# A change to a kernel

A Trainium2 kernel in raw Bass. Each change is traced through the code before it is run; then its result is given, and at the end why.

## The inputs

From the reference program:

~~~python
D_MODEL = 1024
BATCH = 1
SEQ = 1024
DEPTH = 1
PLE_DIM = 256
EPS = 1e-6
HG_HEADS = 4
HG_DK = 128
HG_DV = 128
HG_WIDTH = HG_HEADS * HG_DK
HG_CHUNK = 64
RET_HEADS = 4
RET_DK = 128
RET_DV = 256
RET_QK_WIDTH = RET_HEADS * RET_DK
RET_V_WIDTH = RET_HEADS * RET_DV
RET_CHUNK = 128
ROPE_BASE = 10000.0
IN_SPLITS = [HG_WIDTH, HG_WIDTH, HG_WIDTH, HG_WIDTH,
             RET_QK_WIDTH, RET_QK_WIDTH, RET_V_WIDTH, RET_V_WIDTH,
             D_MODEL, D_MODEL]
IN_TOTAL = sum(IN_SPLITS)
N_GROUPS = 4
EXPERTS_PER_GROUP = 8
N_EXPERTS = N_GROUPS * EXPERTS_PER_GROUP
TOP_K_IN_GROUP = 2
D_EXPERT = 256
kernel_name = 'hybrid_hgrn2_retention_hmoe_block'
_drawn_inputs = setup_inputs
def setup_inputs(seed: int = 0) -> dict:
    key = jax.random.key(seed)
    ks = jax.random.split(key, 24)
    f32 = jnp.float32
    def nrm(k, shape, fan):
        return jax.random.normal(k, shape, f32) * (fan ** -0.5)
    def gain(k, shape):
        return 1.0 + 0.02 * jax.random.normal(k, shape, f32)
    return {
        'x': jax.random.normal(ks[0], (BATCH, SEQ, D_MODEL), f32),
        'p': jax.random.normal(ks[1], (DEPTH, BATCH, SEQ, PLE_DIM), f32),
        'mix_norm': gain(ks[2], (DEPTH, D_MODEL)),
        'w_in': nrm(ks[3], (DEPTH, D_MODEL, IN_TOTAL), D_MODEL),
        'hg_lb_logits': 0.5 * jax.random.normal(ks[4], (DEPTH + 1, HG_WIDTH), f32),
        'hg_norm': gain(ks[5], (DEPTH, HG_DV)),
        'ret_norm': gain(ks[6], (DEPTH, RET_DV)),
        'w_branch_a': nrm(ks[7], (DEPTH, HG_WIDTH, D_MODEL), HG_WIDTH),
        'w_branch_b': nrm(ks[8], (DEPTH, RET_V_WIDTH, D_MODEL), RET_V_WIDTH),
        'w_out': nrm(ks[9], (DEPTH, D_MODEL, D_MODEL), D_MODEL),
        'ffn_norm': gain(ks[10], (DEPTH, D_MODEL)),
        'w_router_group': nrm(ks[11], (DEPTH, D_MODEL, N_GROUPS), D_MODEL),
        'b_router_group': 0.01 * jax.random.normal(ks[12], (DEPTH, N_GROUPS), f32),
        'w_router_expert': nrm(ks[13], (DEPTH, D_MODEL, N_EXPERTS), D_MODEL),
        'b_router_expert': 0.01 * jax.random.normal(ks[14], (DEPTH, N_EXPERTS), f32),
        'w_expert_gate': nrm(ks[15], (DEPTH, N_EXPERTS, D_MODEL, D_EXPERT), D_MODEL),
        'w_expert_up': nrm(ks[16], (DEPTH, N_EXPERTS, D_MODEL, D_EXPERT), D_MODEL),
        'w_expert_down': nrm(ks[17], (DEPTH, N_EXPERTS, D_EXPERT, D_MODEL), D_EXPERT),
        'ple_norm': gain(ks[18], (DEPTH, D_MODEL)),
        'w_ple_gate': nrm(ks[19], (DEPTH, D_MODEL, D_MODEL), D_MODEL),
        'w_ple_proj': nrm(ks[20], (DEPTH, PLE_DIM, D_MODEL), PLE_DIM),
        'final_norm': gain(ks[21], (D_MODEL,)),
    }
def setup_inputs(seed=0):
    import zlib
    import numpy as np
    out = dict(_drawn_inputs(seed))
    spreads = {}
    factors = {'hg_norm': 10.97,
     'ret_norm': 11.892,
     'b_router_group': 6.343,
     'b_router_expert': 14.468,
     'ple_norm': 64.0,
     'final_norm': 7.563,
     'ffn_norm': 3.167}
    for name, (base, spread) in spreads.items():
        noise = np.random.default_rng([zlib.crc32(name.encode()), seed]).standard_normal(out[name].shape)
        drawn = base * np.exp(spread * noise) if base else spread * noise
        out[name] = __import__('jax').numpy.asarray(drawn.astype(out[name].dtype))
    for name, factor in factors.items():
        out[name] = (out[name] * factor).astype(out[name].dtype)
    return out
~~~

## The kernel

This version passes the check below. Parts that the changes do not touch are left out, as marked.

~~~python
from contextlib import ExitStack
import numpy as np
import concourse.bass as bass
import concourse.mybir as mybir
F32 = mybir.dt.float32
F32R = mybir.dt.float32r
I32 = mybir.dt.int32
ALU = mybir.AluOpType
ACT = mybir.ActivationFunctionType
AX = mybir.AxisListType
P = 128
S = 1024
D = 1024
KT = D // P
# ... lines 15 to 34 left out
GROUPS, PER_GROUP = 4, 8
EXPERTS = GROUPS * PER_GROUP
DE = 256
PAIRS = 2 * S
OVER = (PAIRS - 1) // P
COLS = EXPERTS + OVER
LEVELS = [32, 16, 8, 4, 2, 1]
XS, YS = 4, 2
FAR = 1 << 20
CHUNK = 2048
CHUNKS = 3 * EXPERTS
FINALS = 6
# ... lines 47 to 53 stand in the diff
        self.eng, self.sem, self.base, self.n = eng, sem, base, 0
    def add(self, ins):
        ins.then_inc(self.sem, 1)
        self.n += 1
        return self.n
    def wait(self, n=None):
        self.eng.wait_ge(self.sem, self.base + (self.n if n is None else n))
    def link(self, ins):
        self.add(ins)
        self.wait()
def over(eng, n, body):
    body(0)
    if n > 2:
        with eng.Fori(1, n - 1) as i:
# ... lines 68 to 70 left out
def at(i, n):
    return isinstance(i, int) and i == n
# ... lines 73 to 96 left out
    def sem(self, name):
        self.sems.append(self.nc.alloc_semaphore(f"{self.stage}_{name}"))
        return self.sems[-1]
# ... lines 100 to 108 left out
class Ring:
# ... lines 110 to 130 left out
    def split_hi(self, act, i, u, kt=KT):
        act.wait_ge(self.loaded[u], 16 * i + 16)
        if not first(i):
            act.wait_ge(self.used, self.per * (2 * i - 1 + u))
        self.nc.scalar.copy(self.hi[:, u, 0:kt], self.raw[:, u, 0:kt]).then_inc(self.hi_ok, 1)
    def split_lo(self, dve, i, u, kt=KT):
        dve.wait_ge(self.hi_ok, 2 * i + u + 1)
        self.nc.vector.tensor_tensor(self.lo[:, u, 0:kt], self.raw[:, u, 0:kt],
                                     self.hi[:, u, 0:kt].bitcast(F32), ALU.subtract).then_inc(self.lo_ok, 1)
def normalised_values(nc, dram, kept):
    W, BLOCKS, QUARTERS = 512, (HI, RV, RV + 512), 4
    KQ = KT // QUARTERS
    with Memory(nc, "vals") as m:
# ... lines 144 to 167 left out
        def store_before(eng, g):
            if g >= 4:
                eng.wait_ge(stored[g % 2], (g - 4) // 2 + 1)
# ... lines 171 to 197 left out
        def _(act):
            def weights(b, n):
# ... lines 200 to 202 left out
                nc.scalar.copy(w_hi[:, b % 2, quarter(n), :], w_raw[:, b % 2, quarter(n), :]).then_inc(w_hi_ok, 1)
# ... lines 204 to 212 left out
            def high(t):
                for half in range(2):
                    act.wait_ge(turned_ok, 2 * t + half + 1)
                    ks = slice(4 * half, 4 * half + 4)
                    nc.scalar.copy(hT_hi[:, ks, t * P:(t + 1) * P], turned[:, t % 2, ks, :]).then_inc(hT_hi_ok, 1)
            def store(b, t):
                act.wait_ge(full, group(b, t) + 1)
                col = b * W
                nc.scalar.copy(values[:, t, col:col + W], sums[:, group(b, t) % 4, :]).then_inc(stored[0], 1)
# ... lines 222 to 241 left out
            for u in range(2):
                act.wait_ge(kept["asked"]["hgrn"][u], 16)
                nc.scalar.copy(ring_hi[:, u], ring_raw[:, u]).then_inc(kept["hgrn_split"][0], 1)
# ... lines 245 to 304 left out
        def _(pe):
# ... lines 306 to 313 left out
            def products(b, t):
# ... lines 315 to 330 left out
            for t in range(TT):
                products(0, t)
                if t + 2 < TT:
                    turn(t + 2)
            for b in (1, 2):
                for t in range(TT):
                    products(b, t)
def first_weights(dram, stage):
    w_in = dram["w_in"].rearrange("(k p) c -> p k c", p=P)
    cols = {"hgrn": (HF, HQ), "reten": (RQ + P, RK + P), "gate": (HGATE, HGATE + P), "merge": (GA, GB)}[stage]
# ... lines 341 to 343 left out
    for half in halves:
        cols = slice(half * HALF, (half + 1) * HALF)
# ... lines 346 to 350 left out
def hgrn_heads(nc, dram, kept):
# ... lines 352 to 354 left out
    with Memory(nc, "hgrn") as m:
# ... lines 356 to 410 left out
        def _(act):
# ... lines 412 to 431 left out
            def retention_hi(u):
                act.wait_ge(kept["asked"]["reten"][u], 16)
                act.wait_ge(projected, 2 * HG_HEADS + u + 1)
                nc.scalar.copy(ring.hi[:, u], ring.raw[:, u]).then_inc(kept["reten_split"][0], 1)
            gates_z(0)
            ring.split_hi(act, 1, 0)
            gates_q(0)
            ring.split_hi(act, 1, 1)
            for i in range(HG_HEADS):
                if i + 1 < HG_HEADS:
                    gates_z(i + 1)
                if i + 2 <= HG_HEADS:
                    ring.split_hi(act, i + 2, 0)
                if i + 1 == HG_HEADS:
                    retention_hi(0)
                for half in range(2):
                    act.wait_ge(k_turned, 2 * i + half + 1)
                    nc.scalar.copy(k_tok[:, 4 * half:4 * half + 4, :], turned[half][:]).then_inc(k_tok_ok, 1)
                if i + 1 < HG_HEADS:
                    gates_q(i + 1)
                if i + 2 <= HG_HEADS:
                    ring.split_hi(act, i + 2, 1)
                if i + 1 == HG_HEADS:
                    retention_hi(1)
                for half in range(2):
                    act.wait_ge(out_ok, 2 * i + half + 1)
                    nc.scalar.copy(values[:, 4 * half:4 * half + 4, i * HG_DV:(i + 1) * HG_DV],
                                   outs(i, half)).then_inc(out_stored, 1)
        @block.vector
        def _(dve):
# ... lines 462 to 523 left out
            ring.split_lo(dve, 1, 0)
            queries(0)
            for i in range(HG_HEADS):
# ... lines 527 to 531 left out
                ring.split_lo(dve, i + 1, 1)
# ... lines 533 to 537 left out
                if i + 2 <= HG_HEADS:
                    ring.split_lo(dve, i + 2, 0)
# ... lines 540 to 546 left out
        def _(pe):
# ... lines 548 to 569 left out
            def pair(i, n):
# ... lines 571 to 575 left out
                elif n == 1:
# ... lines 577 to 646 left out
def retention_heads(nc, dram, kept):
    NC = TT
    with Memory(nc, "reten") as m:
# ... lines 650 to 698 left out
        def _(act):
            def copies(i, u):
# ... lines 701 to 704 left out
                nc.scalar.copy(raw[:, u, :], sums[:, u].rearrange("p a b -> p (a b)")).then_inc(copied, 1)
# ... lines 706 to 708 left out
            def head(i):
# ... lines 710 to 715 left out
                for u in range(2):
                    if i + 1 < RET_HEADS:
                        copies(i + 1, u)
                    if i + 2 < RET_HEADS:
                        ring.split_hi(act, i + 1, u)
                for g in range(4):
                    act.wait_ge(out_ok, 4 * i + g + 1)
                    nc.scalar.copy(values[:, 2 * g:2 * g + 2, HG_W + i * RET_DV:HG_W + (i + 1) * RET_DV],
# ... lines 724 to 727 left out
        def _(dve):
# ... lines 729 to 742 left out
            def head(i):
# ... lines 744 to 763 left out
                if i + 2 < RET_HEADS:
                    ring.split_lo(dve, i + 1, 0)
# ... lines 766 to 770 left out
                if i + 2 < RET_HEADS:
                    ring.split_lo(dve, i + 1, 1)
# ... lines 773 to 851 left out
def gate_heads(nc, dram, kept):
# ... lines 853 to 855 left out
    with Memory(nc, "gate") as m:
# ... lines 857 to 875 left out
        def over_pairs(eng, body):
            for i in range(HG_PAIRS):
                body(i)
            with eng.Fori(HG_PAIRS, NJ // 2 - 1) as i:
# ... lines 880 to 894 left out
        def _(act):
            ring.split_hi(act, 0, 0)
            ring.split_hi(act, 0, 1)
# ... lines 898 to 906 left out
            def pair(i):
                for u in range(2):
# ... lines 909 to 914 left out
                    if not at(i, NJ // 2 - 1):
                        ring.split_hi(act, i + 1, u)
                    act.wait_ge(y_ok, t + 1)
                    nc.scalar.copy(y_hi[:, :, bass.ds(t * P, P)],
# ... lines 919 to 921 left out
        def _(dve):
            ring.split_lo(dve, 0, 0)
            ring.split_lo(dve, 0, 1)
# ... lines 925 to 949 left out
            def pair(i):
                for u in range(2):
                    t = 2 * i + u
                    if not at(i, NJ // 2 - 1):
                        ring.split_lo(dve, i + 1, u)
# ... lines 955 to 990 left out
    def at(self, name, kib, shape, dt=F32):
        return self.nc.alloc_sbuf_tensor_at(f"two_{name}", shape, dt, offset=self.start + int(kib * 1024))
    def pair(self, name, kib, shape):
        return self.at(name + "_raw", kib, shape), self.at(name + "_lo", kib, shape, F32R)
class ExpertRing:
    def __init__(self, nc, m, board):
        self.nc = nc
        self.slots = [board.pair(f"chunk{n}", kib, [P, CHUNK]) for n, kib in enumerate(RAW_AT)]
        self.his = [board.at(f"hi{n}", kib, [P, CHUNK], F32R) for n, kib in enumerate(HI_AT)]
# ... lines 1000 to 1002 left out
    def place_of(e, part):
        if part < 2:
            return part if e == 0 else 3 * e - 1 + part
        return 3 * e + 4 if e < EXPERTS - 1 else 3 * e + 2
    @staticmethod
    def chunk_at(n):
        if n >= CHUNKS:
            return n
        for e in range(max(0, n // 3 - 2), min(EXPERTS, n // 3 + 2)):
# ... lines 1012 to 1019 left out
    def high(self, n):
        return self.his[n % HI_SLOTS]
# ... lines 1022 to 1026 left out
    def wait_landed(self, eng, n):
        eng.wait_ge(self.landed[n % SLOTS], 16 * (n // SLOTS) + 16)
    def split_hi(self, act, n):
        self.wait_landed(act, n)
        if n >= HI_SLOTS:
            act.wait_ge(self.used, n - HI_SLOTS + 1)
        self.nc.scalar.copy(self.high(n)[:], self.raw(n)[:]).then_inc(self.hi_ok, 1)
    def split_lo(self, dve, n):
        dve.wait_ge(self.hi_ok, n + 1)
        self.nc.vector.tensor_tensor(self.low(n)[:], self.raw(n)[:], self.high(n)[:].bitcast(F32),
                                     ALU.subtract).then_inc(self.lo_ok, 1)
def second_part(nc, dram, kept, out):
    KA, KB = HG_W // P, RET_V // P
    R = GROUPS + EXPERTS
    T, G, E, N = TT, GROUPS, EXPERTS, PER_GROUP
# ... lines 1042 to 1044 left out
    with Memory(nc, "two") as m:
        board = Board(nc, kept["start"])
        ident = kept["ident"]
        m.sb("room", [P, int(ROOM * 256)])
        banks = m.ps("banks", [P, 8, HALF])
        def banks_at(first_bank, n):
            return banks[:, first_bank:first_bank + n, :].rearrange("p a b -> p (a b)")
# ... lines 1052 to 1080 left out
        either, since = board.at("either", 145.8125, [P, T, E]), board.at("since", 146.8125, [P, T - 1, E])
# ... lines 1082 to 1095 left out
        dst, tok = board.at("dst", 203.78125, [P, E], I32), board.at("tok", 203.90625, [P, E], I32)
# ... lines 1097 to 1114 left out
        slots_mm, slots_ok = m.sem("slots_mm"), m.sem("slots_ok")
        chunks = ExpertRing(nc, m, board)
        x = board.at("x", 0, [P, XS, D])
        xT_hi, xT_lo = zip(*((board.at(f"xT_hi{u}", 16 + 8 * u, [P, KT, P], F32R),
                              board.at(f"xT_lo{u}", 20 + 8 * u, [P, KT, P], F32R)) for u in range(2)))
        y = board.at("y", 32, [P, YS, D])
        y_last = board.at("y_last", 0, [P, 1, D])
        silu = board.at("silu", 40, [P, 2, DE])
# ... lines 1123 to 1129 stand in the diff
        hT_hi_ok, hT_lo_ok, y_ok = m.sem("hT_hi_ok"), m.sem("hT_lo_ok"), m.sem("y_ok")
        owner_ok, over_placed, over_slots_mm = m.sem("owner_ok"), m.sem("over_placed"), m.sem("over_slots_mm")
        over_slots_ok = m.sem("over_slots_ok")
        o = {n: m.sem("over_" + n) for n in ("w_in", "gathered", "x_turned", "w_hi", "w_lo", "xT_hi", "xT_lo", "gu", "silu",
                                             "h", "h_turned", "hT_hi", "hT_lo", "y", "scattered")}
        over_rows = board.at("over_rows", HI_AT[3], [P, 2 * T, P])
        over_prod = board.at("over_prod", 4, [P, 2, T, E])
# ... lines 1137 to 1143 left out
        f_hi = [board.at(f"f_hi{n}", kib, [P, 2, D], F32R) for n, kib in
                enumerate((8, RAW_AT[91 % SLOTS], RAW_AT[92 % SLOTS], HI_AT[0], HI_AT[1], HI_AT[2]))]
        f_raw, f_lo = zip(*((chunks.raw(CHUNKS + n)[:].rearrange("p (k d) -> p k d", k=2),
                             chunks.low(CHUNKS + n)[:].rearrange("p (k d) -> p k d", k=2)) for n in range(FINALS)))
        r = board.at("r", 16, [P, 2, 2, D])
        t_hi = board.at("t_hi", RAW_AT[93 % SLOTS], [P, 2, KT, P], F32R)
        t_lo = board.at("t_lo", RAW_AT[94 % SLOTS], [P, 2, KT, P], F32R)
        res = board.at("res", RAW_AT[95 % SLOTS], [P, 2, D])
# ... lines 1152 to 1158 stand in the diff
        summed3, mean3, rooted3, rstd3 = (m.sem(n) for n in ("summed3", "mean3", "rooted3", "rstd3"))
        gate_mm, proj_mm, gate_ok, mixed = (m.sem(n) for n in ("gate_mm", "proj_mm", "gate_ok", "mixed"))
        summed4, mean4, rooted4, rstd4, res_ok = (m.sem(n) for n in ("summed4", "mean4", "rooted4", "rstd4", "res_ok"))
        half_down, last_y, rows_first, proj_kept = (m.sem(n) for n in ("half_down", "last_y", "rows_first", "proj_kept"))
        scaled_by, last_gain, last_part, last_stored = (m.sem(n) for n in ("scaled_by", "last_gain", "last_part", "last_stored"))
        LAST_PARTS = [(slice(0, HALF), 2, 6, 0), (slice(HALF, HALF + 256), 3, 7, 0), (slice(HALF + 256, D), 4, 7, 256)]
        marks = {}
# ... lines 1166 to 1178 stand in the diff
        def further(eng, n, before, body, after=None):
            with eng.If(n > 0):
                if before is not None:
                    before()
                with eng.Fori(0, OVER) as j:
                    with eng.If(n > j):
                        body(j)
                if after is not None:
                    after()
        @block.vector
        def _(dve):
            V = nc.vector
            def gated_by(c, n, half=None):
                part = sig[:, n] if half is None else sig[:, n, half * HALF:(half + 1) * HALF]
                sums = banks_at(4 + 2 * n, 2) if half is None else banks[:, 4 + 2 * n + half, :]
                dve.wait_ge(multiplied, products(c, 2 + n, 1 if half is None else half))
# ... lines 1195 to 1203 left out
            ring.split_lo(dve, 0, 0)
            def tile(c):
                for n in range(1, 4):
                    ring.split_lo(dve, *slot(c, n), kt=kts[n])
                gated_by(c, 0)
                ring.split_lo(dve, *slot(c + 1, 0))
# ... lines 1210 to 1215 left out
            for n in range(1, 4):
                ring.split_lo(dve, *slot(last, n), kt=kts[n])
# ... lines 1218 to 1345 left out
            evict(8 + t)
            gained_row(t, 1)
            statistics(t)
            place_ranks(4, 6, 2)
            logit(t)
            choose_group(6, 8)
            choose_experts(6, 8)
# ... lines 1353 to 1358 stand in the diff
            link(V.scalar_tensor_tensor(out=dst[:], in0=banks[:, 4, 0:E], scalar=-1.0, in1=empty[:],
                                        op0=ALU.add, op1=ALU.add))
            V.tensor_scalar(tok[:], dst[:], FAR | (S - 1), None, ALU.bitwise_and).then_inc(slots_ok, 1)
            link(V.tensor_copy(count[:], banks[:, 5, 0:E]))
            def x_lo(e):
                dve.wait_ge(xT_hi_ok, e + 1)
                V.tensor_tensor(xT_lo[e % 2][:].rearrange("p k t -> p (k t)"), banks_at(0, 2),
# ... lines 1366 to 1388 left out
            def owners():
                link(V.tensor_copy(cnt_i[:], count[:]))
                link(V.tensor_scalar(cnt_j[:], cnt_i[:], P - 1, None, ALU.add))
                link(V.tensor_scalar(cnt_i[:], cnt_j[:], 7, None, ALU.arith_shift_right))
                link(V.tensor_copy(more[:], cnt_i[:]))
                link(V.tensor_scalar(more[:], more[:], -1.0, 0.0, ALU.add, ALU.max))
                link(V.tensor_tensor_scan(incl[:], count_ones[:], more[:], 0.0, ALU.mult, ALU.add))
                link(V.tensor_tensor(excl[:], incl[:], more[:], ALU.subtract))
# ... lines 1397 to 1420 stand in the diff
                    mm = V.tensor_tensor(f_lo[n][:, k], f_raw[n][:, k], f_hi[n][:, k].bitcast(F32), ALU.subtract)
                else:
                    mm = V.scalar_tensor_tensor(out=f_lo[n][:, k], in0=f_raw[n][:, k],
                                                scalar=ple_gain[:, 2 * (n - 2) + k:2 * (n - 2) + k + 1],
                                                in1=f_hi[n][:, k].bitcast(F32), op0=ALU.mult, op1=ALU.subtract)
                mm.then_inc(f_lo_ok, 1)
            f_split(0, 0)
            h_lo(EXPERTS - 1)
            f_split(0, 1)
            f_split(1, 0)
            f_split(1, 1)
            e = EXPERTS - 1
            dve.wait_ge(chunks.used, CHUNKS)
            V.tensor_copy(y_last[:, 0, HALF:D], banks[:, 1, :]).then_inc(last_y, 1)
            for k in range(2):
                f_split(2, k)
            def over_place():
# ... lines 1438 to 1445 left out
                marks["owners"] = v.n
# ... lines 1447 to 1468 left out
            def spill(j):
# ... lines 1470 to 1474 left out
                V.tensor_tensor(xT_lo[0][:].rearrange("p k t -> p (k t)"), banks_at(0, 2),
# ... lines 1476 to 1478 left out
                dve.wait_ge(o["hT_hi"], j + 1)
                V.tensor_tensor(hT_lo[:, 0], banks[:, 4, 0:DE].rearrange("p (k t) -> p k t", k=KD),
                                hT_hi[:, 0].bitcast(F32), ALU.subtract).then_inc(o["hT_lo"], 1)
            further(dve, more_tiles, over_place, spill)
            def add_experts(t):
                u = t % 2
                if t == 0:
# ... lines 1486 to 1493 stand in the diff
                        cols = slice(half * HALF, (half + 1) * HALF)
                        V.scalar_tensor_tensor(out=x2[:, t, cols], in0=r[:, u, 1, cols], scalar=weight[:, 1, t:t + 1],
                                               in1=x2[:, t, cols], op0=ALU.mult, op1=ALU.add).then_inc(added, 1)
                    return
                dve.wait_ge(rows_in[u], 32 * (t // 2) + (32 if u else 16))
                for k in range(2):
                    if k:
# ... lines 1501 to 1503 left out
            def low(t):
# ... lines 1505 to 1512 left out
                V.tensor_tensor(t_lo[:, t % 2].rearrange("p k t -> p (k t)"), banks_at(0, 2),
                                t_hi[:, t % 2].bitcast(F32).rearrange("p k t -> p (k t)"), ALU.subtract).then_inc(t_lo_ok, 1)
            def first_rstd(t):
                dve.wait_ge(summed3, t + 1)
                V.tensor_scalar(stat[:, 1, t:t + 1], stat[:, 0, t:t + 1], EPS, None, ALU.add).then_inc(mean3, 1)
                dve.wait_ge(rooted3, t + 1)
                V.reciprocal(stat[:, 3, t:t + 1], stat[:, 2, t:t + 1]).then_inc(rstd3, 1)
# ... lines 1520 to 1531 stand in the diff
                    V.tensor_tensor(x2[:, t, cols], x2[:, t, cols], gate[:, cols], ALU.add).then_inc(mixed, 1)
            def last_mix():
                t, u = TT - 1, (TT - 1) % 2
                dve.wait_ge(proj_mm, t + 1)
                dve.wait_ge(stored[u], 16 * (t // 2))
                for n, (cols, _, bank, c) in enumerate(LAST_PARTS):
                    width = cols.stop - cols.start
                    dve.wait_ge(gate_ok, 2 * t + n + 1)
                    V.tensor_tensor(gate[:, cols], banks[:, bank, c:c + width], gate[:, cols], ALU.mult).then_inc(mixed, 1)
# ... lines 1541 to 1556 left out
            def back(t):
                u = t % 2
                dve.wait_ge(summed4, 2 * t + 2)
                V.tensor_scalar(stat[:, 6, t:t + 1], stat[:, 4, t:t + 1], stat[:, 5, t:t + 1], EPS,
                                ALU.add, ALU.add).then_inc(mean4, 1)
                dve.wait_ge(rooted4, t + 1)
                V.reciprocal(stat[:, 4, t:t + 1], stat[:, 7, t:t + 1]).then_inc(rstd4, 1)
                dve.wait_ge(rstd4, t + 1)
                if t >= 2:
# ... lines 1566 to 1577 stand in the diff
            for t in range(TT):
                if t + 1 < TT:
                    low(t + 1)
                    first_rstd(t + 1)
                if t == TT - 1:
                    last_mix()
                    continue
                mix(t)
# ... lines 1586 to 1589 left out
        def _(sp):
# ... lines 1591 to 1611 left out
            sp.wait_ge(multiplied, products(last, 1, 1))
            for k in range(last):
                sp.dma_start(m_raw[:, k], dram["merged"][k * P:(k + 1) * P, :]).then_inc(m_in[k], 16)
            sp.wait_ge(multiplied, products(last, 3, 1))
# ... lines 1616 to 1647 left out
            for n in range(SLOTS, CHUNKS + FINALS):
                chunks.load(sp, dram, n)
            more_tiles = further_tiles(sp)
            def spill(j):
                sp.wait_ge(chunks.used, CHUNKS + j)
                e = sp.value_load(owner_i[0:1, bass.ds(j, 1)], min_val=0, max_val=EXPERTS - 1)
# ... lines 1654 to 1658 left out
            further(sp, more_tiles, lambda: sp.wait_ge(over_placed, marks["owners"]), spill, lambda: sp.wait_ge(results_ok, 1))
# ... lines 1660 to 1679 left out
        def _(act):
            A = nc.scalar
            ring.split_hi(act, 0, 0)
            def sigmoid(c, n):
                act.wait_ge(multiplied, products(c, n, 1))
# ... lines 1685 to 1689 left out
                A.activation(sig[:, n], banks_at(2 * n, 2), ACT.Sigmoid).then_inc(sig_ok, 1)
            def tile(c):
                ring.split_hi(act, *slot(c, 1))
                for n in range(2):
                    sigmoid(c, n)
                    ring.split_hi(act, *slot(c, 2 + n), kt=kts[2 + n])
                if not at(c, last):
                    ring.split_hi(act, *slot(c + 1, 0))
            over(act, KT, tile)
            def wo_split(n, ks):
                A.copy(wo_hi[n][:, ks, :], wo_raw[n][:, ks, :]).then_inc(wo_hi_ok, 1)
# ... lines 1701 to 1703 left out
            def m_split(k):
                act.wait_ge(m_in[k], 16)
                A.copy(m_hi[:, k], m_raw[:, k]).then_inc(m_hi_ok, 1)
            def last_half(half):
                cols = slice(half * HALF, (half + 1) * HALF)
                act.wait_ge(merged_ok, last + half + 1)
                A.copy(m_hi[:, last, cols], sig[:, 0, cols]).then_inc(last_hi_ok, 1)
# ... lines 1711 to 1720 left out
            def square(t, half):
# ... lines 1722 to 1725 left out
                A.activation(sq[:, cols], x2[:, t, cols], ACT.Square, scale=D ** -0.5,
                             accum_out=stat[:, half, t:t + 1]).then_inc(summed, 1)
            def copy(t, part):
                act.wait_ge(turned_ok[part], t + 1)
                if t >= 2:
                    act.wait_ge(routed, t - 1)
                A.copy(whole[:, t % 2, 4 * part:4 * part + 4, :], banks[:, part, :].rearrange("p (k t) -> p k t", t=P)
                       ).then_inc(copied[part], 1)
            act.wait_ge(late_consts, 16 * 8)
            for t in range(TT):
                copy(t, 0)
                square(t, 0)
                square(t, 1)
                copy(t, 1)
                act.wait_ge(mean_ok, t + 1)
                A.activation(stat[:, 3, t:t + 1], stat[:, 2, t:t + 1], ACT.Sqrt).then_inc(rooted, 1)
                act.wait_ge(rstd_ok, t + 1)
                act.wait_ge(row_gained, 2 * t + 2)
                A.activation(rows[:, t % 2, :], rows[:, t % 2, :], ACT.Copy, scale=stat[:, 4, t:t + 1]).then_inc(row_ok, 1)
                act.wait_ge(row_ok, t + 1)
                act.dma_start(dram["rows"][t * P:(t + 1) * P, :], rows[:, t % 2, :]).then_inc(rows_out[t % 2], 16)
            def x_hi(e):
# ... lines 1748 to 1750 left out
                A.copy(xT_hi[e % 2][:].rearrange("p k t -> p (k t)"), banks_at(0, 2)).then_inc(xT_hi_ok, 1)
            def h_hi(e):
                act.wait_ge(h_turned, e + 1)
                if e >= 2:
                    act.wait_ge(chunks.used, chunks.place_of(e - 2, 2) + 1)
                A.copy(hT_hi[:, e % 2], banks[:, 4, 0:DE].rearrange("p (k t) -> p k t", k=KD)).then_inc(hT_hi_ok, 1)
            def store(e):
                act.wait_ge(chunks.used, chunks.place_of(e, 2) + 1)
                if e >= YS:
                    act.wait_ge(scattered[e % YS], 16 * (e // YS))
# ... lines 1761 to 1768 stand in the diff
            for half, (ready, done) in enumerate(((first_turned, first_hi), (x_turned, xT_hi_ok))):
                act.wait_ge(ready, 1)
                A.copy(xT_hi[0][:, 4 * half:4 * half + 4, :], banks[:, half, :].rearrange("p (k t) -> p k t", t=P)
                       ).then_inc(done, 1)
            for e in range(EXPERTS):
                if e:
# ... lines 1775 to 1781 stand in the diff
                if e >= 2:
                    act.wait_ge(h_turned, e - 1)
                A.activation(silu[:, e % 2, :], banks[:, 2 + e % 2, 0:DE], ACT.Silu).then_inc(silu_ok, 1)
                if e == 2:
# ... lines 1786 to 1792 stand in the diff
                for k in range(2):
                    if n < 2:
                        mm = A.copy(f_hi[n][:, k], f_raw[n][:, k])
                    else:
                        mm = A.activation(f_hi[n][:, k], f_raw[n][:, k], ACT.Copy,
                                          scale=ple_gain[:, 2 * (n - 2) + k:2 * (n - 2) + k + 1])
                    mm.then_inc(f_hi_ok, 1)
            act.wait_ge(x_turned, EXPERTS)
            f_split(0)
            h_hi(EXPERTS - 1)
            act.wait_ge(chunks.used, 92)
            f_split(1)
            store(EXPERTS - 2)
            e = EXPERTS - 1
            act.wait_ge(half_down, 1)
            A.copy(y_last[:, 0, 0:HALF], banks[:, 0, :]).then_inc(last_y, 1)
            act.wait_ge(chunks.used, 93)
            f_split(2)
            def spill(j):
                act.wait_ge(o["w_in"], 48 * j + 48)
                for c in range(3):
                    A.copy(chunks.his[c][:], chunks.raw(93 + c)[:]).then_inc(o["w_hi"], 1)
                act.wait_ge(o["x_turned"], j + 1)
                A.copy(xT_hi[0][:].rearrange("p k t -> p (k t)"), banks_at(0, 2)).then_inc(o["xT_hi"], 1)
                act.wait_ge(o["gu"], j + 1)
                A.activation(silu[:, 0, :], banks[:, 2, 0:DE], ACT.Silu).then_inc(o["silu"], 1)
                act.wait_ge(o["h_turned"], j + 1)
                A.copy(hT_hi[:, 0], banks[:, 4, 0:DE].rearrange("p (k t) -> p k t", k=KD)).then_inc(o["hT_hi"], 1)
# ... lines 1821 to 1827 stand in the diff
                        act.wait_ge(turned3, half + 1)
                        A.copy(t_hi[:, 0, 4 * half:4 * half + 4, :], banks[:, half, :].rearrange("p (k t) -> p k t", t=P)
                               ).then_inc(t_hi_ok, 1)
                    return
                act.wait_ge(turned3, t + 2)
                if t >= 2:
                    act.wait_ge(gate_mm, 2 * t - 2)
# ... lines 1835 to 1841 stand in the diff
            def first_root(t):
                act.wait_ge(mean3, t + 1)
                A.activation(stat[:, 2, t:t + 1], stat[:, 1, t:t + 1], ACT.Sqrt).then_inc(rooted3, 1)
            def gates(t):
                act.wait_ge(rstd3, t + 1)
                for half in range(2):
                    cols = slice(half * HALF, (half + 1) * HALF)
# ... lines 1849 to 1851 left out
                    A.activation(gate[:, cols], banks[:, 2 + half, :], ACT.Sigmoid, scale=stat[:, 3, t:t + 1]).then_inc(gate_ok, 1)
            def second_square(t):
# ... lines 1854 to 1856 left out
                for half in range(2):
                    cols = slice(half * HALF, (half + 1) * HALF)
                    act.wait_ge(mixed, 4 * t + 2 * half + 2)
                    A.activation(sq3[:, cols], x2[:, t, cols], ACT.Square, scale=D ** -0.5,
                                 accum_out=stat[:, 4 + half, t:t + 1]).then_inc(summed4, 1)
            def second_root(t):
                act.wait_ge(mean4, t + 1)
                A.activation(stat[:, 7, t:t + 1], stat[:, 6, t:t + 1], ACT.Sqrt).then_inc(rooted4, 1)
            def last_gates():
                t, u = TT - 1, (TT - 1) % 2
                act.wait_ge(rstd3, t + 1)
                def part(n):
                    cols, bank, _, _ = LAST_PARTS[n]
                    act.wait_ge(gate_mm, 2 * t + n + 1)
                    act.wait_ge(mixed, 4 * t - 2 + 2 * min(n, 1))
                    A.activation(gate[:, cols], banks[:, bank, 0:cols.stop - cols.start], ACT.Sigmoid,
                                 scale=stat[:, 3, t:t + 1]).then_inc(gate_ok, 1)
                def square(n):
# ... lines 1875 to 1877 left out
                    A.activation(sq3[:, cols], x2[:, t, cols], ACT.Square, scale=D ** -0.5,
# ... lines 1879 to 1882 left out
                square(1)
                part(2)
                A.activation(empty[:, 0:1], stat[:, 1, t:t + 1], ACT.Sqrt).then_inc(scaled_by, 1)
                square(2)
                second_root(t)
                act.wait_ge(rstd4, t + 1)
                act.wait_ge(last_gain, 3)
# ... lines 1890 to 1900 stand in the diff
            for t in range(TT):
                if t + 1 < TT:
                    high(t + 1)
                    if t:
                        act.wait_ge(summed4, 2 * t)
                    else:
                        act.wait_ge(summed3, 1)
# ... lines 1908 to 1916 left out
        def _(pool):
# ... lines 1918 to 1920 left out
            def scatter(b, column, sem, y=y):
                pool.indirect_dma_start(dram["results"], bass.IndirectOffsetOnAxis(ap=column, axis=0),
                                        y[:, b, :], None, bounds_check=PAIRS - 1, oob_is_err=False).then_inc(sem, 16)
# ... lines 1924 to 1935 left out
            for s in range(EXPERTS + 2):
                nxt = s + XS
                if nxt < EXPERTS:
                    pool.wait_ge(x_turned, s + 1)
                    gather(nxt % XS, tok[:, nxt:nxt + 1], gathered[nxt % XS])
                e = s - 3
                if 0 <= e:
                    pool.wait_ge(y_ok, 2 * e + 2)
# ... lines 1944 to 1950 stand in the diff
                for j in range(OVER):
                    with pool.If(n > j):
                        gather(0, over_tok[:, j:j + 1], o["gathered"])
                        pool.wait_ge(o["y"], 2 * j + 2)
                        scatter(0, over_dst[:, j:j + 1], o["scattered"])
                        pool.wait_ge(o["scattered"], 16 * j + 16)
                nc.gpsimd.memset(stat[:, 0, :], 0.0).then_inc(results_ok, 1)
        @block.tensor
        def _(pe):
# ... lines 1960 to 1983 left out
            def project(n, t, sums, waits=False, between=None):
                for k in range(KT):
# ... lines 1986 to 1989 left out
                    elif waits:
# ... lines 1991 to 1996 left out
            for n in range(2):
                pe.wait_ge(wo_lo_ok, n + 1)
                for t in range(TT):
# ... lines 2000 to 2004 left out
                    elif t % 2 == 0:
# ... lines 2006 to 2105 left out
            def down(u, hi, lo, bank=5, halfway=None):
                for half in range(2):
# ... lines 2108 to 2111 left out
                    mm = three_passes(nc, banks[:, bank + half, :], parts)
# ... lines 2113 to 2123 left out
            def last_down(e):
# ... lines 2125 to 2127 left out
                if e == EXPERTS - 1:
# ... lines 2129 to 2134 left out
            for e in range(EXPERTS):
# ... lines 2136 to 2145 left out
                if e + 1 < EXPERTS:
# ... lines 2147 to 2153 left out
                if e == 2:
                    more_tiles = further_tiles(pe)
            last_down(EXPERTS - 1)
            def over_slots():
# ... lines 2158 to 2163 left out
                pe.wait_ge(y_ok, 2 * EXPERTS - 2)
            def spill(j):
# ... lines 2166 to 2176 left out
                pe.wait_ge(o["y"], 2 * j + 2)
            further(pe, more_tiles, over_slots, spill)
            def proj(t):
                if t == 0:
                    pe.wait_ge(f_lo_ok, 4)
                elif t == 1:
                    pe.wait_ge(last_y, 2)
# ... lines 2184 to 2190 stand in the diff
                        (f_hi[1][:, k, t * P:(t + 1) * P], f_lo[1][:, k, t * P:(t + 1) * P], f_hi[0][:, k, cols], f_lo[0][:, k, cols])
                        for k in range(KP)])
# ... lines 2193 to 2199 stand in the diff
                    if t == 0 and k % 4 == 0:
                        pe.wait_ge(added, 2 + k // 4)
                    elif k == 0:
                        pe.wait_ge(added, added_by(t))
                    mm = nc.tensor.transpose(banks[:, k // 4, (k % 4) * P:(k % 4 + 1) * P], x2[:, t, k * P:(k + 1) * P], ident[:])
                    if t == 0 and k == 3:
                        mm.then_inc(turned3, 1)
# ... lines 2207 to 2214 left out
                        if j == 0:
                            pe.wait_ge(f_lo_ok, 2 * f + 2)
                    nc.tensor.matmul(sums, t_hi[:, u, k, :], f_hi[f][:, j, cols], start=(k == 0), stop=False)
                    nc.tensor.matmul(sums, t_hi[:, u, k, :], f_lo[f][:, j, cols], start=False, stop=False)
                    mm = nc.tensor.matmul(sums, t_lo[:, u, k, :], f_hi[f][:, j, cols], start=False, stop=(k == last))
                mm.then_inc(gate_mm, 1)
            def gate_half(t, half):
# ... lines 2222 to 2230 stand in the diff
                gate_half(t, 0)
                if t + 1 < TT:
                    turn_rows(t + 1)
                if LEAD + 1 <= t < TT - 1:
                    proj(t + 1)
                if t < TT - 1:
                    gate_half(t, 1)
# ... lines 2238 to 2240 left out
            for cols, bank, _, _ in LAST_PARTS[1:]:
                gate_cols(t, cols, banks[:, bank, 0:cols.stop - cols.start])
# ... lines 2243 to 2300 left out
def layout(x, p, mix_norm, w_in, hg_lb_logits, hg_norm, ret_norm, w_branch_a, w_branch_b, w_out,
# ... lines 2302 to 2305 left out
    def chunks(gate, up, down, finals):
        both = np.stack([gate, up], axis=2).reshape(EXPERTS, 2, KT // 2, P, 2 * DE).transpose(0, 1, 3, 2, 4)
        ends = down.reshape(EXPERTS, 1, DE // P, P, D).transpose(0, 1, 3, 2, 4)
        both, ends = both.reshape(EXPERTS, 2, P, CHUNK), ends.reshape(EXPERTS, 1, P, CHUNK)
# ... lines 2310 to 2335 left out
~~~

## The check

Each version is built for the chip and then run in the instruction-level simulator with its race detector on. The run must end, and the outputs must be finite and agree with the reference within bounds. A version can fail by a data race, a semaphore race, a deadlock, NaN or inf, wrong values, a read of memory that it has not written, or a refusal by the build. The simulator fills memory that was never written with NaN and refuses most reads of bytes that still belong to an earlier tile.

## Change 1, to the kernel above

~~~diff
--- before.py
+++ after.py
@@ -47,7 +47,7 @@
 RAW_AT = (64, 192, 88, 96, 120, 128, 136, 72, 80, 144, 184)
 HI_AT = (46, 54, 104, 112)
 SLOTS, HI_SLOTS = len(RAW_AT), len(HI_AT)
-LEAD = 2
+LEAD = 4
 ROOM_AT, ROOM = 184, 23.3125
 class Steps:
     def __init__(self, eng, sem, base=0):
@@ -1123,7 +1123,7 @@
         hT_hi, hT_lo = board.at("hT2_hi", 42, [P, 2, KD, P], F32R), board.at("hT2_lo", 44, [P, 2, KD, P], F32R)
         zeroed = m.sem("zeroed")
         gathered = [m.sem(f"gathered{b}") for b in range(XS)]
-        scattered = [m.sem(f"scattered{b}") for b in range(YS)]
+        scattered, last_scattered = [m.sem(f"scattered{b}") for b in range(YS)], m.sem("last_scattered")
         first_turned, first_hi, first_lo, warmed = (m.sem(n) for n in ("first_turned", "first_hi", "first_lo", "warmed"))
         x_turned, xT_hi_ok, xT_lo_ok = m.sem("x_turned"), m.sem("xT_hi_ok"), m.sem("xT_lo_ok")
         silu_ok, h_ok, h_turned = m.sem("silu_ok"), m.sem("h_ok"), m.sem("h_turned")
@@ -1152,7 +1152,7 @@
         gate = board.at("gate", 0, [P, D])
         out_gain = board.at("out_gain", 4, [P, D])
         sq3 = board.at("sq3", 40, [P, D])
-        pr = board.at("pr", HI_AT[3], [P, LEAD, D])
+        pr = [board.at("pr", HI_AT[3], [P, 2, D]), y]
         results_ok, f_hi_ok, f_lo_ok, out_gain_in = (m.sem(n) for n in ("results_ok", "f_hi_ok", "f_lo_ok", "out_gain_in"))
         rows_in, stored = [m.sem(f"rows_in{u}") for u in range(2)], [m.sem(f"stored{u}") for u in range(2)]
         added, turned3, t_hi_ok, t_lo_ok = (m.sem(n) for n in ("added", "turned3", "t_hi_ok", "t_lo_ok"))
@@ -1166,13 +1166,18 @@
         block = m.block()
         def added_by(t):
             return 2 * t + 3
+        def proj_bank(t):
+            return 2 - 2 * t if t < 2 else 4 + 2 * (t % 2)
+        def kept_product(t):
+            return pr[0][:, t, :] if t < 2 else pr[1][:, 3 - t, :]
         def slot(c, n):
             return 2 * c + n // 2, n % 2
         def products(c, n, half):
             return 8 * c + 2 * n + half + 1
         def scatter_waits(eng):
             for b in range(YS):
-                eng.wait_ge(scattered[b], 16 * len(range(b, EXPERTS, YS)))
+                eng.wait_ge(scattered[b], 16 * len(range(b, EXPERTS - 1, YS)))
+            eng.wait_ge(last_scattered, 16)
         def further_tiles(eng):
             eng.wait_ge(owner_ok, 1)
             return eng.value_load(owner_i[0:1, OVER:OVER + 1], min_val=0, max_val=OVER)
@@ -1353,6 +1358,7 @@
             place_rows(4, 6)
             place_ranks(6, 8, 3)
             place_rows(6, 8)
+            chunks.split_lo(dve, 0)
             dve.wait_ge(slots_mm, 1)
             dve.wait_ge(warmed, 16)
             link(V.tensor_scalar(empty[:], banks[:, 4, 0:E], 0.0, float(FAR + 1), ALU.is_equal, ALU.mult))
@@ -1397,24 +1403,27 @@
                 V.tensor_copy(owner_i[:, OVER:OVER + 1], incl[:, E - 1:E]).then_inc(owner_ok, 1)
             link(V.memset(count_ones[:], 1.0))
             weight_logits()
-            chunks.split_lo(dve, 0)
             weights()
+            chunks.split_lo(dve, 1)
             first_x_lo()
-            chunks.split_lo(dve, 1)
-            owners()
-            more_tiles = further_tiles(dve)
             for e in range(EXPERTS):
                 if e:
                     h_lo(e - 1)
                 ahead = [chunks.place_of(e + 1, 0), chunks.place_of(e + 1, 1), chunks.place_of(e, 2)] if e < EXPERTS - 1 else [
                     chunks.place_of(e, 2)]
                 chunks.split_lo(dve, ahead[0])
+                if e == 0:
+                    chunks.split_lo(dve, ahead[1])
                 dve.wait_ge(silu_ok, e + 1)
                 V.tensor_tensor(silu[:, e % 2, :], silu[:, e % 2, :], banks[:, 2 + e % 2, DE:2 * DE], ALU.mult).then_inc(h_ok, 1)
                 if e < EXPERTS - 1:
                     x_lo(e + 1)
-                    chunks.split_lo(dve, ahead[1])
+                    if e:
+                        chunks.split_lo(dve, ahead[1])
                     chunks.split_lo(dve, ahead[2])
+                if e == 1:
+                    owners()
+                    more_tiles = further_tiles(dve)
             def f_split(n, k):
                 dve.wait_ge(f_hi_ok, 2 * n + k + 1)
                 if n < 2:
@@ -1486,8 +1495,6 @@
                     dve.wait_ge(rows_first, 16)
                     V.scalar_tensor_tensor(out=x2[:, t, :], in0=r[:, u, 0, :], scalar=weight[:, 0, t:t + 1],
                                            in1=x2[:, t, :], op0=ALU.mult, op1=ALU.add).then_inc(added, 1)
-                    for k in range(2):
-                        f_split(4, k)
                     dve.wait_ge(rows_in[0], 16)
                     dve.wait_ge(added, 1)
                     for half in range(2):
@@ -1520,12 +1527,12 @@
             def mix(t):
                 u = t % 2
                 if t < LEAD:
-                    dve.wait_ge(proj_kept, t + 1)
+                    dve.wait_ge(proj_kept, LEAD)
                 else:
                     dve.wait_ge(proj_mm, t + 1)
                 for half in range(2):
                     cols = slice(half * HALF, (half + 1) * HALF)
-                    products = pr[:, t, cols] if t < LEAD else banks[:, 4 + 2 * u + half, :]
+                    products = kept_product(t)[:, cols] if t < LEAD else banks[:, 4 + 2 * u + half, :]
                     dve.wait_ge(gate_ok, 2 * t + half + 1)
                     V.tensor_tensor(gate[:, cols], products, gate[:, cols], ALU.mult).then_inc(mixed, 1)
                     dve.wait_ge(mixed, 4 * t + 2 * half + 1)
@@ -1566,12 +1573,11 @@
                     dve.wait_ge(stored[u], 16 * (t // 2))
                 V.scalar_tensor_tensor(out=res[:, u, :], in0=x2[:, t, :], scalar=stat[:, 4, t:t + 1], in1=out_gain[:],
                                        op0=ALU.mult, op1=ALU.mult).then_inc(res_ok, 1)
-            for k in range(2):
-                f_split(3, k)
+            for n in range(3, FINALS):
+                for k in range(2):
+                    f_split(n, k)
             add_experts(0)
             low(0)
-            for k in range(2):
-                f_split(5, k)
             add_experts(1)
             first_rstd(0)
             dve.wait_ge(out_gain_in, 16)
@@ -1761,8 +1767,8 @@
                 for half in range(2):
                     A.copy(y[:, e % YS, half * HALF:(half + 1) * HALF], banks[:, 5 + half, :]).then_inc(y_ok, 1)
             act.wait_ge(out_full, 16)
-            chunks.split_hi(act, 0)
-            chunks.split_hi(act, 1)
+            for n in range(HI_SLOTS):
+                chunks.split_hi(act, n)
             act.wait_ge(placed, marks["exps"])
             A.activation(g4s[:], g4s[:], ACT.Exp).then_inc(exps, 1)
             A.activation(p2[:], den[:], ACT.Exp).then_inc(exps, 1)
@@ -1775,7 +1781,8 @@
                     h_hi(e - 1)
                 ahead = [chunks.place_of(e + 1, 0), chunks.place_of(e + 1, 1), chunks.place_of(e, 2)] if e < EXPERTS - 1 else [
                     chunks.place_of(e, 2)]
-                chunks.split_hi(act, ahead[0])
+                if e:
+                    chunks.split_hi(act, ahead[0])
                 if e >= 2:
                     store(e - 2)
                 act.wait_ge(chunks.used, chunks.place_of(e, 1) + 1)
@@ -1786,7 +1793,8 @@
                     more_tiles = further_tiles(act)
                 if e < EXPERTS - 1:
                     x_hi(e + 1)
-                    chunks.split_hi(act, ahead[1])
+                    if e:
+                        chunks.split_hi(act, ahead[1])
                     chunks.split_hi(act, ahead[2])
             def f_split(n):
                 chunks.wait_landed(act, CHUNKS + n)
@@ -1821,7 +1829,7 @@
                 act.wait_ge(chunks.used, CHUNKS + j + 1)
                 for half in range(2):
                     A.copy(y[:, 0, half * HALF:(half + 1) * HALF], banks[:, 5 + half, :]).then_inc(o["y"], 1)
-            further(act, more_tiles, None, spill)
+            further(act, more_tiles, None, spill, lambda: act.wait_ge(results_ok, 1))
             def high(t):
                 if t == 0:
                     for half in range(2):
@@ -1835,7 +1843,9 @@
                 A.copy(t_hi[:, t % 2].rearrange("p k t -> p (k t)"), banks_at(0, 2)).then_inc(t_hi_ok, 1)
             def keep_product(t):
                 act.wait_ge(proj_mm, t + 1)
-                A.copy(pr[:, t, :], banks_at(2 - 2 * t, 2)).then_inc(proj_kept, 1)
+                if t >= 2:
+                    act.wait_ge(scattered[3 - t], 16 * len(range(3 - t, EXPERTS - 1, YS)))
+                A.copy(kept_product(t), banks_at(proj_bank(t), 2)).then_inc(proj_kept, 1)
             def first_square(t):
                 act.wait_ge(added, added_by(t))
                 A.activation(sq3[:], x2[:, t, :], ACT.Square, scale=D ** -0.5, accum_out=stat[:, 0, t:t + 1]).then_inc(summed3, 1)
@@ -1890,11 +1900,10 @@
                 A.activation(res[:, u, HALF:D], res[:, u, HALF:D], ACT.Copy, scale=stat[:, 5, t:t + 1]).then_inc(scaled_by, 1)
                 act.wait_ge(scaled_by, 2)
                 act.dma_start(out[t * P:(t + 1) * P, HALF:D], res[:, u, HALF:D]).then_inc(last_stored, 16)
-            f_split(3)
-            keep_product(0)
-            f_split(4)
-            keep_product(1)
-            f_split(5)
+            for n in range(3, FINALS):
+                f_split(n)
+            for t in (1, 0, 2, 3):
+                keep_product(t)
             high(0)
             first_square(0)
             first_root(0)
@@ -1944,7 +1953,7 @@
                     scatter(e % YS, dst[:, e:e + 1], scattered[e % YS])
             n = further_tiles(pool)
             pool.wait_ge(last_y, 2)
-            scatter(0, dst[:, EXPERTS - 1:EXPERTS], scattered[(EXPERTS - 1) % YS], y_last)
+            scatter(0, dst[:, EXPERTS - 1:EXPERTS], last_scattered, y_last)
             with pool.If(n > 0):
                 scatter_waits(pool)
                 pool.wait_ge(over_slots_ok, 1)
@@ -2184,7 +2193,9 @@
                     pe.wait_ge(y_ok, 2 * EXPERTS - 2)
                 elif t >= LEAD + 2:
                     pe.wait_ge(mixed, 4 * t - 4)
-                bank = 2 - 2 * t if t < LEAD else 4 + 2 * (t % 2)
+                elif t >= LEAD:
+                    pe.wait_ge(proj_kept, t - 1)
+                bank = proj_bank(t)
                 for half in range(2):
                     cols = slice(half * HALF, (half + 1) * HALF)
                     mm = three_passes(nc, banks[:, bank + half, :], [
@@ -2193,7 +2204,7 @@
                 mm.then_inc(proj_mm, 1)
             def turn_rows(t):
                 if t == 0:
-                    pe.wait_ge(proj_kept, LEAD)
+                    pe.wait_ge(proj_kept, 2)
                 else:
                     pe.wait_ge(t_lo_ok, t + 1)
                 for k in range(KT):
@@ -2222,9 +2233,10 @@
                 if t:
                     pe.wait_ge(gate_ok, 2 * t - 1 + half)
                 gate_cols(t, slice(half * HALF, (half + 1) * HALF), banks[:, 2 + half, :])
-            for t in range(LEAD + 2):
+            for t in range(LEAD + 1):
                 proj(t)
             turn_rows(0)
+            proj(LEAD + 1)
             for t in range(TT):
                 if t:
                     pe.wait_ge(t_lo_ok, t + 2)
~~~

### Trace

1. The hunks in order.
- `LEAD` 2 to 4.
- New semaphore `last_scattered`.
- `pr` becomes a list: `[P, 2, D]` at `HI_AT[3]` = 112 KiB, plus `y` at 32 KiB (`[P, YS, D]`, 8 KiB, 32 to 40).
- New helpers `proj_bank` and `kept_product`. `scatter_waits` now counts `EXPERTS - 1` plus `last_scattered`.
- DVE: `split_lo(0)` moves before the `slots_mm` wait, `split_lo(1)` moves after `weights()`, `ahead[1]` at e=0 comes earlier, and `owners()` moves to the end of e=1.
- DVE: `f_split(4)` and `f_split(5)` move ahead of `add_experts(0)`. `mix` waits `proj_kept` at LEAD.
- ACT: four early `split_hi`, with e=0 splits trimmed. `further` gains an `after` wait. `keep_product` runs in the order 1, 0, 2, 3.
- Pool: the last scatter uses `last_scattered`.
- PE: `proj` waits, `turn_rows(0)` waits `proj_kept` 2, and `proj(LEAD + 1)` follows `turn_rows(0)`.

2. ACT chunk order. `place_of(0,0)` = 0, `place_of(0,1)` = 1, `place_of(1,0)` = 2, `place_of(1,1)` = 3, `place_of(0,2)` = 4. The early loop splits 0, 1, 2, 3. At e=0 `ahead` = [2, 3, 4]; only 4 is split there, waiting `used >= 1`. At e=1 `ahead` = [5, 6, 7]. ACT order therefore stays 0 to 7. DVE order is 0, 1, 2, 3, 4, also monotone. `hi_ok` and `lo_ok` counts match the chunk indices.

3. Do the early hi writes overlap live memory? Hi slots occupy 46–54, 54–62, 104–112 and 112–120 KiB. Slots 2 and 3 used to be written at e=0 after `first_x` work; now they are written before `exps`. The only printed tenants near them are `over_rows` and `pr` at 112, both later. `either` at 145.8125, `since` at 146.8125, `dst` at 203.78 and `ROOM_AT` = 184 lie elsewhere. Residents such as `wo_hi`, `rows` and `whole` are in left-out lines. Before that loop ACT waits `out_full` 16, and its own copy and row work is finished. Raw chunks 2 and 3 sit at 88 and 96 KiB and their landing is waited for. Router work by DVE is not placed in the print, so this stays open.

4. DVE `split_lo(0)` now precedes the `slots_mm` wait. Its lo destination is `slots[0]`: raw 64–72 and a lo address taken from `pair`. In `pair`, raw and lo are both made at `kib`: `self.at(name + "_raw", kib, shape), self.at(name + "_lo", kib, shape, F32R)`. The lo overwrites its raw, so no new region is touched. Could ACT be waiting on DVE while DVE waits on ACT? DVE needs `hi_ok` 1. ACT issues split 0 after `out_full` 16, itself after ACT's routing tile work; `rows` work on DVE precedes this point. `out_full` is set in left-out lines. If what sets it waited on something DVE does later, a cycle would appear; no printed line shows one.

5. ACT's four splits precede its `placed` wait for exps. Chunks 0–3 must land. Loads for `n < SLOTS` are in left-out SP lines. The old code needed chunks 0 and 1 before exps. Chunks 2 and 3 load to slots 2 and 3 regardless of exps unless SP waits on a later event, and no such wait is printed.

6. `owners()` moves to the end of e=1 on DVE. Who needs `owner_ok`? ACT calls `further_tiles` at `e == 2`, after the silu of e=2 and before `x_hi(3)`. PE calls it at `e == 2`, at the loop end. Pool and SP call it after their loops. DVE at e=1 needs `silu_ok` 2, `x_lo(2)` needing `xT_hi_ok` 3, and chunks 6 and 7. ACT gives `x_hi(2)` and splits 6 and 7 in its e=1. Chunk 7 reuses hi slot 3 and needs `used >= 4`, chunk 3's use. Chunks 2 and 3 are expert 1's gate/up, used by PE in its e=0 or e=1 body before any e=2 call. The old code already had `split_hi(7)` at e=1. No cycle forms.

7. What do `owners()` outputs alias? It reads `count`, writes `cnt_i`, `cnt_j`, `more`, `incl`, `excl` and `owner_i`, and uses `count_ones`, which is still set earlier. Did `x_lo`, `h_lo` or chunk loads overwrite these temporaries between e=0 and e=1? `RAW_AT` contains 184, slot 10 (184–192), and 192, slot 1 (192–200). The room spans 184 to 207.3. `either` at 145.8 lies past slot 6 (136–144), while slot 9 is 144–152. So `board` router temporaries at 145.8 are overwritten by chunk 9's load, which SP guards somewhere. The addresses of `count`, `cnt_i` and `more` are in left-out lines. `dst` and `tok` at 203.78 show small persistent items above 200 KiB. The old `owners()` already ran after `split_lo(1)`, and its inputs stood beside such items; the delay is the risk, and the deciding addresses are not printed.

8. PE `proj` banks: t=0 gives 2, t=1 gives 0, t=2 gives 4, t=3 gives 6, t=4 gives 4, t=5 gives 6. t=1 waits `last_y` 2, which releases banks 0 and 1. t=2 uses banks 4 and 5: the left-out branch head belongs to `pe.wait_ge(y_ok, 2 * EXPERTS - 2)` = 62, after store(30), releasing banks 5 and 6. Bank 4's last reader, `h_lo(31)` on DVE, precedes DVE's `last_y`. t=4: `t >= LEAD` waits `proj_kept` 3, and t=5 waits 4. Keeps come in order 1, 0, 2, 3, so 3 means product 2 is kept (bank 4 free) and 4 means product 3 is kept (bank 6 free). For t=6, `mixed >= 20` means t=4 is fully mixed, since each tile adds 4.

9. Does `keep_product` order hang? ACT waits `proj_mm` 2, then 1, 3, 4. PE emits 0 to 4 in order, with t=4 needing `proj_kept` 3, which ACT reaches after `proj_mm` 3. Then `turn_rows(0)` waits `proj_kept` 2, satisfied only after keeps 1 and 0, so banks 0 to 3 are free. `proj(5)` waits 4. `proj(t + 1)` in the loop starts at t=5, giving 6 and 7. Gate 0 on banks 2 and 3 follows.

10. Do the kept products' destinations hold live data? `pr[0]` at 112–120 is hi slot 3; chunks 91 and 95 use it. Keep 1 follows `proj_mm` 2, after PE passed `last_y` and chunk work. With overflow, `over_rows` also lies there; PE's `proj` follows its spill. `pr[1]` = `y`: t=2 writes y[1] and t=3 writes y[0]. t=2 waits `scattered[1]` for range(1,31,2) = 15, so 240. t=3 waits `scattered[0]` for range(0,31,2) = 16, so 256; expert 31 now signals `last_scattered`. Both totals are reachable and final. For spills, which use y[0], ACT's new `after` waits `results_ok`, set by Pool after the last scatter wait.

11. Does `results_ok` double count? Pool's memset adds 1 only in overflow. SP waits it in its `after`. The left-out SP lines must still cover `last_scattered`, presumably through `scatter_waits(sp)` before the row reads. It is reached by name, so the changed helper covers it. Pool's scatter waits likewise add it.

12. Is y (32–40) under any other late tile? `r` at 16 is `[P,2,2,D]`, 16 KiB: 16–32. `sq3` is 40–44, `gate` 0–4, `out_gain` 4–8, and `f_hi[0]` 8–16. No overlap with y. The stored products survive until mix.

13. `f_split(4)` and `f_split(5)` on DVE now precede `add_experts(0)`. ACT issues f_splits 3 to 5 before the keeps, waiting only for landings. Order 3, 4, 5 matches `f_hi_ok` 8, 10, 12 and `f_lo_ok`. `f_hi[4]` is at HI_AT[1] = 54 and `f_hi[5]` at 104. `FINALS` loads 99, 100 and 101 go to slots 0, 1 and 2, raw 64, 192 and 88. Their landings depend on `used` values that PE has already reached before the projections. PE's `proj(0)` waits `f_lo_ok` 4, met by DVE's earlier splits of 0 and 1.

14. `mix(0)` waits `proj_kept` 4. DVE reaches it after `low(0)`, `add_experts(1)` and more; ACT keeps all four before `high(0)`, so the count is met without DVE's mix. The scatters for t=2 and t=3 depend on Pool, whose overflow part follows other scatters. No circle. The single-engine increments on ACT make each value unambiguous.

15. Weighing. The banks, counts and y lifetimes close. The riskiest printed access is ACT's `A.copy(kept_product(t), …)` into y, closed by the `scattered[3 - t]` wait and the separate `last_scattered`. What remains open is early hi slots 2 and 3 and the later `owners()` temporaries, whose neighbours are not printed. The forecast is a pass, with an SBUF race as the main alternative.

Verdict before the run: it passes the check (chance of passing: 69 in 100).

### Result

The version passed the check. It also gave the right result on a Trainium2 chip.

## Why change 1 passed

A near version failed with a semaphore race:

~~~text
SemaphoreRace: Activation (I-7489) waits for semaphore $176 two_scattered1 >= 240, which can be met by Pool (I-7934) (incremented it to 240) and also by Pool (I-7952) (incremented it to 256): on hardware the wait may pass after either.
~~~

From that version to this one:

~~~diff
--- before.py
+++ after.py
@@ -1124,5 +1124,5 @@
         zeroed = m.sem("zeroed")
         gathered = [m.sem(f"gathered{b}") for b in range(XS)]
-        scattered = [m.sem(f"scattered{b}") for b in range(YS)]
+        scattered, last_scattered = [m.sem(f"scattered{b}") for b in range(YS)], m.sem("last_scattered")
         first_turned, first_hi, first_lo, warmed = (m.sem(n) for n in ("first_turned", "first_hi", "first_lo", "warmed"))
         x_turned, xT_hi_ok, xT_lo_ok = m.sem("x_turned"), m.sem("xT_hi_ok"), m.sem("xT_lo_ok")
@@ -1177,5 +1177,6 @@
         def scatter_waits(eng):
             for b in range(YS):
-                eng.wait_ge(scattered[b], 16 * len(range(b, EXPERTS, YS)))
+                eng.wait_ge(scattered[b], 16 * len(range(b, EXPERTS - 1, YS)))
+            eng.wait_ge(last_scattered, 16)
         def further_tiles(eng):
             eng.wait_ge(owner_ok, 1)
@@ -1953,5 +1954,5 @@
             n = further_tiles(pool)
             pool.wait_ge(last_y, 2)
-            scatter(0, dst[:, EXPERTS - 1:EXPERTS], scattered[(EXPERTS - 1) % YS], y_last)
+            scatter(0, dst[:, EXPERTS - 1:EXPERTS], last_scattered, y_last)
             with pool.If(n > 0):
                 scatter_waits(pool)
~~~

`A.copy(kept_product(t), ...)` now writes kept products 2 and 3 into `y`, from which Pool's scatters read. Product 2 goes to `y[1]`, last used by expert 29. ACT waits `scattered[3 - t]` at `16 * len(range(3 - t, EXPERTS - 1, YS))`: 15 scatters, 240, for t = 2, and 16 scatters, 256, for t = 3.

In the near version, expert 31's scatter, which reads `y_last`, also incremented `scattered[1]`, taking it to 256. The message names this: the wait for `two_scattered1 >= 240` can be met by the increment to 240 and by the one to 256. Nothing in between holds the last scatter back until expert 29's scatter is done: the waits in between are on `y_ok`, before expert 30's scatter, on `owner_ok`, in `further_tiles(pool)`, and on `last_y`.

The rule is the message's, and the Trainium skill's DMA page gives the reason: when two DMAs in flight share a semaphore, early engine completions of the later one can fill the earlier one's count. The wait could then pass while expert 29's rows are still being read from `y[1]`.

Here `scatter(0, dst[:, EXPERTS - 1:EXPERTS], last_scattered, y_last)` leaves 240 and 256 as the final values. `scatter_waits` uses the same ranges and adds `eng.wait_ge(last_scattered, 16)`, so waits through that helper still cover expert 31.

The trace in hindsight. The forecast was right. Step 10 decided it: 240 and 256, final because expert 31 signals `last_scattered`.

Step 3 is false: "The only printed tenants near them are `over_rows` and `pr` at 112". `f_hi[5]` is at `HI_AT[2]`, 104 KiB, also written later. Step 8 is false for overflow runs: "Bank 4's last reader, `h_lo(31)` on DVE"; `spill` reads `banks[:, 4, 0:DE]` later.

Steps 3, 4, 5 and 7 left open the early hi slots, `out_full`, the early loads and the `owners()` temporaries; the pass settles these for the simulator's run. Step 7's "which SP guards somewhere" and step 11's "presumably through `scatter_waits(sp)`" rested on left-out lines. Step 8 is also false in "the left-out branch head belongs to `pe.wait_ge(y_ok, 2 * EXPERTS - 2)`": by the line numbers, that wait directly follows `pe.wait_ge(last_y, 2)`, so it stands in the `elif t == 1:` branch, and t = 2 is covered because PE issues it after t = 1.

To carry over. When a change adds a wait for an intermediate total of a DMA semaphore, look for a later DMA that increments the same semaphore without being ordered after that wait or after the increments it counts, and recount every other wait if that DMA gets its own semaphore.
